# A change to a kernel

A Trainium2 kernel in Tile. Each change is traced through the code before it is run; then its result is given, and at the end why.

## The inputs

From the reference program:

~~~python
D_MODEL = 2048
BATCH = 1
SEQ = 512
DEPTH = 1
CHUNK = 64
HEAD_DIM = 128
N_HEADS_SB = 8
N_HEADS_FOX = 8
W_SB = N_HEADS_SB * HEAD_DIM
W_FOX = N_HEADS_FOX * HEAD_DIM
MIX_WIDTH = W_SB + W_FOX
IN_COLS = 3 * W_SB + 3 * W_FOX + N_HEADS_FOX
D_FF = 4 * D_MODEL
Q_BLOCK = 128
EPS = 1e-6
kernel_name = "hybrid_stickbreaking_fox_block"
_drawn_inputs = setup_inputs
def setup_inputs(seed: int = 0) -> dict:
    key = jax.random.key(seed)
    ks = jax.random.split(key, 12)
    f32 = jnp.float32
    x = jax.random.normal(ks[0], (BATCH, SEQ, D_MODEL), f32)
    g_attn = 1.0 + 0.05 * jax.random.normal(ks[1], (DEPTH, D_MODEL), f32)
    w_in = jax.random.normal(ks[2], (DEPTH, D_MODEL, IN_COLS), f32) * D_MODEL ** -0.5
    b_f = jax.random.uniform(ks[3], (DEPTH, N_HEADS_FOX), f32, 1.0, 4.0)
    g_out_sb = 1.0 + 0.05 * jax.random.normal(ks[4], (DEPTH, W_SB), f32)
    g_out_fox = 1.0 + 0.05 * jax.random.normal(ks[5], (DEPTH, W_FOX), f32)
    w_out = jax.random.normal(ks[6], (DEPTH, MIX_WIDTH, D_MODEL), f32) * MIX_WIDTH ** -0.5
    g_mlp = 1.0 + 0.05 * jax.random.normal(ks[7], (DEPTH, D_MODEL), f32)
    w_up = jax.random.normal(ks[8], (DEPTH, D_MODEL, D_FF), f32) * D_MODEL ** -0.5
    w_down = jax.random.normal(ks[9], (DEPTH, D_FF, D_MODEL), f32) * D_FF ** -0.5
    g_final = 1.0 + 0.05 * jax.random.normal(ks[10], (D_MODEL,), f32)
    return {"x": x, "g_attn": g_attn, "w_in": w_in, "b_f": b_f,
            "g_out_sb": g_out_sb, "g_out_fox": g_out_fox, "w_out": w_out,
            "g_mlp": g_mlp, "w_up": w_up, "w_down": w_down, "g_final": g_final}
def setup_inputs(seed=0):
    import zlib
    import numpy as np
    out = dict(_drawn_inputs(seed))
    spreads = {}
    factors = {}
    for name, (base, spread) in spreads.items():
        noise = np.random.default_rng([zlib.crc32(name.encode()), seed]).standard_normal(out[name].shape)
        drawn = base * np.exp(spread * noise) if base else spread * noise
        out[name] = __import__('jax').numpy.asarray(drawn.astype(out[name].dtype))
    for name, factor in factors.items():
        out[name] = (out[name] * factor).astype(out[name].dtype)
    return out
~~~

## The kernel

This version passes the check below. Parts that the changes do not touch are left out, as marked.

~~~python
from contextlib import ExitStack
import concourse.bass as bass
import concourse.tile as tile
from concourse import mybir
from concourse._compat import with_exitstack
from concourse.masks import make_identity
F32 = mybir.dt.float32
F32R = mybir.dt.float32r
AF = mybir.ActivationFunctionType
ALU = mybir.AluOpType
PSUM = bass.MemoryType.PSUM
P = 128
NT = 512
TB = NT // P
D = 2048
KC = D // P
NH = 8
DFF = 4 * D
EPS = 1e-6
SCALE = P ** -0.5
NEG = -1.0e30
WSB = NH * P
O1 = 6 * WSB
NU = DFF // P // 2
OFF_Q = [896, 1024, 512, 0]
OFF_T = [0, 512, 1024, 896]
@with_exitstack
def block_kernel(ctx, tc, x, g_attn, w_in, b_f, g_out_sb, g_out_fox, w_out, g_mlp, w_up, w_down, g_final, y):
    nc = tc.nc
    pe, act, dve, pool, sp = nc.tensor, nc.scalar, nc.vector, nc.gpsimd, nc.sync
    x = x[0]
    y = y[0]
    w_in, w_out, w_up, w_down = w_in[0], w_out[0], w_up[0], w_down[0]
    cp = ctx.enter_context(tc.tile_pool(name="const", bufs=1))
    wp = ctx.enter_context(tc.tile_pool(name="w", bufs=3))
    cp.tile([P, 96], F32, name="pad0")
    pad = ctx.enter_context(tc.tile_pool(name="pad", bufs=1, side="right"))
    pad.tile([P, 120], F32, name="pad2")
    mixp_cm = tc.tile_pool(name="mix", bufs=1, side="right", reuse_waits="tile")
    mixp = mixp_cm.__enter__()
    mixed = mixp.tile([P, 2 * NH, NT], F32, name="mixed")
    up_cm = tc.tile_pool(name="u", bufs=1, side="right", reuse_waits="tile")
    up = up_cm.__enter__()
    dp = ctx.enter_context(tc.tile_pool(name="dp", bufs=1, space=bass.MemoryType.DRAM))
    acc_cm = tc.tile_pool(name="acc", bufs=4, space=PSUM, reuse_waits="tile")
    acc = acc_cm.__enter__()
    lows, last_heads = [None], [None] * 5
    def split(hi, lo, src, scale=None):
        if scale is None:
            ins = act.copy(hi, src)
            lows[0] = dve.tensor_tensor(lo, src, hi.bitcast(F32), op=ALU.subtract)
        else:
            ins = act.mul(hi, src, scale)
            lows[0] = dve.scalar_tensor_tensor(lo, src, scale, hi.bitcast(F32), op0=ALU.mult, op1=ALU.subtract)
        return ins
    more_parts, turn = [], [0]
    def hi_lo(n):
        turn[0] += 1
        i = turn[0] % (3 + len(more_parts))
        if i >= 3:
            return [w[:, :n] for w in more_parts[i - 3]()]
        return [wp.tile([P, 2 * NT], F32R, tag=f"w{c}", name=f"w{c}")[:, :n] for c in "hl"]
    def load_w(src, a, b):
        raw = wp.tile([P, a, b], F32, tag="wraw", name="wraw")
        src = src if isinstance(src, list) else [src]
        for i, r in enumerate(src):
            n = b // len(src)
            sp.dma_start(raw[:, :, i * n:(i + 1) * n], r)
        out = []
        per = min(a, 2 * NT // b)
        for i in range(0, a, per):
            hi, lo = (w.rearrange("p (a b) -> p a b", a=per) for w in hi_lo(per * b))
            split(hi, lo, raw[:, i:i + per, :])
            out += [(hi[:, j, :], lo[:, j, :]) for j in range(per)]
        return out
    def mm3(out, sh, sl, mh, ml, first, last):
        pe.matmul(out, sh, mh, start=first, stop=False, skip_group_check=True)
        pe.matmul(out, sh, ml, start=False, stop=False, skip_group_check=True)
        return pe.matmul(out, sl, mh, start=False, stop=last, skip_group_check=True)
    def rsqrt(out, v, a, b):
        act.activation(a, v, AF.Ln)
        act.activation(a, a, AF.Exp, scale=-0.5)
        dve.scalar_tensor_tensor(b, a, -0.5, v, op0=ALU.mult, op1=ALU.mult)
        dve.tensor_tensor(b, b, a, op=ALU.mult)
        dve.scalar_tensor_tensor(out, b, 1.5, a, op0=ALU.add, op1=ALU.mult)
    def row_rstd(ss, name):
        v = cp.tile([P, TB], F32, name=name + "v")
        dve.tensor_reduce(v, ss, axis=mybir.AxisListType.X, op=ALU.add)
        dve.tensor_scalar(v, v, 1.0 / D, EPS, op0=ALU.mult, op1=ALU.add)
        a = cp.tile([P, TB], F32, name=name + "a")
        b = cp.tile([P, TB], F32, name=name + "b")
        rsqrt(v, v, a, b)
        return v
    def along_free(trp, r, wide):
        for t in range(TB):
            dve.tensor_copy(wide[:, t * P:(t + 1) * P], r[:, t:t + 1].to_broadcast([P, P]))
        ps = trp.tile([P, NT], F32, tag="tr", name="trb")
        for t in range(TB):
            pe.transpose(ps[:, t * P:(t + 1) * P], wide[:, t * P:(t + 1) * P], ident)
        return ps
    def u_tile(c):
        return tuple(up.tile([P, NT], F32R, tag=f"u{p}{c}", name=f"u{p}") for p in "hl")
    ident = cp.tile([P, P], F32, name="ident")
    make_identity(nc, ident)
    g_rows = cp.tile([KC, P], F32, name="g_rows")
    act.dma_start(g_rows, g_attn[0].rearrange("(h p) -> h p", p=P))
    act.preload_act_table_set("natural_log_exp_and_others")
    g_in = cp.tile([P, KC], F32, name="g_in")
    g_rest = cp.tile([P, KC + 2 * NH], F32, name="g_rest")
    g_up, g_sb, g_fx = g_rest[:, :KC], g_rest[:, KC:KC + NH], g_rest[:, KC + NH:]
    bf = cp.tile([P, NH], F32, name="bf")
    cp.tile([P, 16], F32, name="pad1")
    sums = cp.tile([P, TB, 4], F32, name="ss1")
    ss1, last_sum, before_last = sums[:, :, :2], sums[:, 0, 2:3], sums[:, 1, 2:3]
    ss2 = cp.tile([P, TB, 4], F32, name="ss2")
    ss3 = cp.tile([P, TB, 4], F32, name="ss3")
    wsums = dp.tile([P, NH // 2, 4, 2, 2, NT], F32, name="wsums")
    whigh = dp.tile([P, NH // 2, 2, 2, NT], F32, name="whigh")
    A_ORDER = (1, 4, 5, 6, 2, 7, 3)
    ROOMS = [f"f{c}{p}" for c in "hl" for p in A_ORDER]
    EARLY = [ROOMS[i] for i in (0, 1, 2, 3, 12, 13, 6, 7)]
    form1 = ctx.enter_context(tc.tile_pool(name="form1", bufs=1, reuse_waits="tile"))
    with tc.tile_pool(name="att", bufs=1, side="right", reuse_waits="tile") as at:
        utri = at.tile([P, P], F32R, name="utri")
        onesr = at.tile([P, P], F32R, name="onesr")
        h4 = [[form1.tile([P, 4, NT], F32R, tag=EARLY[2 * i + j], name=f"h{c}{i}") for j, c in enumerate("HL")] for i in range(KC // 4)]
        hH, hL = ([h4[k // 4][c][:, k % 4, :] for k in range(KC)] for c in range(2))
        xq = x.rearrange("(t p) c -> p t c", p=P)
        def transpose_x(k, trp):
            c, i = divmod(k, 4)
            ps = trp.tile([P, NT], F32, tag="tr", name="tr")
            for t in range(TB):
                pe.transpose(ps[:, t * P:(t + 1) * P], mixed[:, 4 * c + t, i * P:(i + 1) * P], ident)
            return split(hH[k], hL[k], ps, g_in[:, k:k + 1])
        def accumulate_v(c0, m, steps, prepare=None, more=None):
            per = NT // m
            banks = [acc.tile([P, NT], F32, tag="acc", name="accv") for _ in range(2 if more is not None else TB // per)]
            if more is not None:
                banks += [more.tile([P, NT], F32, tag="more", name="accm") for _ in range(2)]
            ps = [banks[t // per][:, t % per * m:(t % per + 1) * m] for t in range(TB)]
            k1 = 0
            for step in steps:
                k0, k1 = k1, k1 + step
                if prepare is not None:
                    prepare(k0, step)
                w = load_w([w_in[k0 * P:(k0 + step) * P, c:c + m // len(c0)].rearrange("(a p) c -> p a c", p=P) for c in c0],
                           step, m)
                for t in range(TB):
                    ts = slice(t * P, (t + 1) * P)
                    for i in range(step):
                        k = k0 + i
                        mm3(ps[t], hH[k][:, ts], hL[k][:, ts], *w[i], k == 0 and t % per == 0, k == KC - 1)
            return ps
        def take_v(ps, pairs=1):
            vs = [tuple(at.tile([P, TB, 2 * P], F32R, tag=f"v{c}", name=f"v{c}", bufs=3) for c in "hl") for _ in range(pairs)]
            for t in range(TB):
                for i, (vh, vl) in enumerate(vs):
                    split(vh[:, t, :], vl[:, t, :], ps[t][:, i * 2 * P:(i + 1) * 2 * P], r1[:, t:t + 1])
                    last_heads[2] = lows[0]
            return vs
        def project_q(c0, c, rb):
            ps = acc.tile([P, NT], F32, tag="acc", name="accq")
            step = 8
            for k0 in range(0, KC, step):
                w = load_w(w_in[k0 * P:(k0 + step) * P, c0:c0 + P].rearrange("(a p) c -> p a c", p=P), step, P)
                for i in range(step):
                    k = k0 + i
                    mm3(ps, *w[i], hH[k], hL[k], k == 0, k == KC - 1)
            f = at.tile([P, NT], F32, tag="uh4", name="qf")
            dve.tensor_tensor(f, ps, rb, op=ALU.mult)
            hi, lo = u_tile(c)
            split(hi, lo, f)
            return hi, lo
        def wide(name, dt=F32):
            return at.tile([P, 1280], dt, tag=name, name=name)
        def scores(q, k):
            s = atp.tile([P, 1536], F32, tag="s", name="s")
            for i in (3, 2, 0, 1):
                n = (i + 1) * P
                qs = slice(i * P, (i + 1) * P)
                mm3(s[:, OFF_Q[i]:OFF_Q[i] + n], q[0][:, qs], q[1][:, qs], k[0][:, :n], k[1][:, :n], i != 0, True)
            return s[:, :1280]
        def rows(w):
            return [w[:, OFF_Q[i]:OFF_Q[i] + (i + 1) * P] for i in range(TB)]
        def causal(w, op, fill):
            for d, n in ((w[:, P:1280].rearrange("p (a b) -> p a b", b=384)[:, :, 256:], 3), (w[:, 896:1024], 1)):
                pool.affine_select(out=d, in_=d, compare_op=op, fill=fill, base=0,
                                   pattern=[[0, n], [-1, P]] if n > 1 else [[-1, P]], channel_multiplier=1)
        def weigh(h, v, hc, w, gv, left=2):
            pt = atp.tile([P, 1536], F32, tag="s", name="pt")
            for j in range(TB):
                for i in range(j, TB):
                    last_heads[3] = pe.transpose(pt[:, OFF_T[j] + (i - j) * P:OFF_T[j] + (i - j + 1) * P],
                                 w[:, OFF_Q[i] + j * P:OFF_Q[i] + (j + 1) * P], ident)
            ph, pl = wide("ph", F32R), wide("pl", F32R)
            split(ph, pl, pt[:, :1280])
            hs = slice(hc * P, (hc + 1) * P)
            if left == 0:
                oq = atp.tile([P, 1536], F32, tag="s", name="oq")
                o, q = oq[:, :NT], oq[:, NT:2 * NT]
            else:
                o, q = atp.tile([P, NT], F32, tag="o", name="o"), None
            for j in range(TB):
                n = NT - j * P
                js = slice(OFF_T[j], OFF_T[j] + n)
                last_heads[0] = mm3(o[:, j * P:], v[0][:, j, hs], v[1][:, j, hs], ph[:, js], pl[:, js], j == 0, j == TB - 1)
            if left == 0:
                os_, ra = (at.tile([P, NT], F32, name=f"{c}_last") for c in ("os", "ra"))
            else:
                os_ = at.tile([P, NT], F32, tag="ul4", name="os")
                ra = at.tile([P, NT], F32, tag="uh5", name="ra")
            if left == 1:
                n1 = at.tile([P, 2 * NT], F32, tag="vh", name="n1", bufs=3)
                n2 = at.tile([P, 2 * NT], F32R, tag="vl", name="n2", bufs=3)
            else:
                n1, n2 = wide("ph"), wide("pl", F32R)
            sq, va = n1[:, :NT], n1[:, NT:2 * NT]
            sh, sl = n2[:, :NT], n2[:, NT:2 * NT]
            act.activation(sq, o, AF.Square)
            act.copy(os_, o)
            split(sh, sl, sq)
            if q is None:
                q = atp.tile([P, NT], F32, tag="o", name="ssq")
            pe.matmul(q, onesr, sh, start=True, stop=False)
            last_heads[1] = pe.matmul(q, onesr, sl, start=False, stop=True)
            dve.tensor_scalar(va, q, 1.0 / P, EPS, op0=ALU.mult, op1=ALU.add)
            rsqrt(va, va, ra, sq)
            dve.scalar_tensor_tensor(mixed[:, h, :], os_, gv, va, op0=ALU.mult, op1=ALU.mult)
        def attend_sb(h, v, hc, q, k):
            s = scores(q, k)
            w = wide("w")
            act.activation(w, s, AF.Abs)
            act.activation(w, w, AF.Exp, scale=-1.0)
            act.activation(w, w, AF.Ln, bias=1.0)
            dve.scalar_tensor_tensor(w, s, 0.0, w, op0=ALU.max, op1=ALU.add)
            causal(w, ALU.is_gt, 0.0)
            for r in rows(w):
                dve.tensor_tensor_scan(r[:, ::-1], r[:, ::-1], r[:, ::-1], 0.0, op0=ALU.add, op1=ALU.max)
            dve.tensor_tensor(w, s, w, op=ALU.subtract)
            act.activation(w, w, AF.Exp)
            causal(w, ALU.is_gt, 0.0)
            weigh(h, v, hc, w, g_sb[:, h:h + 1], NH - 1 - h)
        def attend_fox(h, v, hc, q, k):
            ck = atp.tile([P, NT], F32, tag="o", name="ck")
            pe.matmul(ck, nsel[:, h, :], ckT, start=True, stop=True)
            cb = at.tile([P, NT], F32, tag="ul5", name="cb")
            act.copy(cb, ck)
            s = scores(q, k)
            w = wide("w")
            for i, r in enumerate(rows(s)):
                dve.scalar_tensor_tensor(rows(w)[i], r, cq[:, i, h:h + 1], cb[:, :(i + 1) * P], op0=ALU.add, op1=ALU.add)
            causal(w, ALU.is_ge, NEG)
            ml = at.tile([P, P], F32, tag="ml", name="ml")
            mx, l = ml[:, :TB], ml[:, 16:16 + TB]
            for i, r in enumerate(rows(w)):
                dve.tensor_reduce(mx[:, i:i + 1], r, axis=mybir.AxisListType.X, op=ALU.max)
            dve.tensor_scalar(mx, mx, -1.0, None, op0=ALU.mult)
            for i, r in enumerate(rows(w)):
                act.activation(r, r, AF.Exp, bias=mx[:, i:i + 1], accum_out=l[:, i:i + 1])
            dve.reciprocal(l, l)
            for i, r in enumerate(rows(w)):
                dve.tensor_scalar(r, r, l[:, i:i + 1], None, op0=ALU.mult)
            weigh(NH + h, v, hc, w, g_fx[:, h:h + 1])
        o0 = 3 * WSB
        order = [NH + h for h in (6, 7, 0, 1, 2, 3, 4, 5)] + list(range(NH))
        def v_columns(h):
            return 2 * WSB + h * P if h < NH else o0 + 2 * WSB + (h - NH) * P
        with tc.tile_pool(name="tr0", bufs=2, space=PSUM) as trp:
            def columns(out, v, n):
                ps = trp.tile([P, NT], F32, tag="tr", name="trg")
                pe.transpose(ps[:, :n], v, ident[:n, :n])
                dve.tensor_copy(out, ps[:, :n])
            def column_vectors(out, *rows):
                n = sum(r.shape[0] for r in rows)
                v = at.tile([n, P], F32, tag="rows", name="rows")
                i = 0
                for r in rows:
                    act.dma_start(v[i:i + r.shape[0], :], r)
                    i += r.shape[0]
                columns(out, v, n)
            X_AT = {0: 1, 1: 1, 2: 2, 4: 2, 6: 2, 8: 4, 12: 4}
            xb = mixed.rearrange("p (c t) n -> p c t n", t=TB)
            def prepare(k, step):
                if k in X_AT:
                    c, i = divmod(k, 4)
                    sp.dma_start(mixed[:, 4 * c:4 * c + 4, i * P:(i + X_AT[k]) * P], xq[:, :, k * P:(k + X_AT[k]) * P])
                if k == 0:
                    columns(g_in, g_rows, KC)
                for j in range(k, k + step):
                    last = transpose_x(j, trp)
                    if j >= KC // 2:
                        for t in range(TB):
                            for c in (0, 2):
                                if j == (KC // 2 + t if c == 0 else KC - 1):
                                    with tc.issue_after(last.ins):
                                        junk = wide("ph")[:, :2 * NT].rearrange("p (a b) -> p a b", a=2)
                                        act.activation(junk, xb[:, c:c + 2, t, :], AF.Square,
                                                       accum_out=ss1[:, t, c // 2:c // 2 + 1])
            ps = accumulate_v([v_columns(order[0])], 2 * P + NH, [1, 1] + [2] * 7, prepare, trp)
            column_vectors(g_rest, *(g[0].rearrange("(h p) -> h p", p=P) for g in (g_mlp, g_out_sb, g_out_fox)))
            act.dma_start(bf, b_f.to_broadcast([P, NH]))
            r1 = row_rstd(ss1, "r1")
            psr = along_free(trp, r1, at.tile([P, NT], F32, tag="uh4", name="rw"))
            rb = at.tile([P, NT], F32, name="rb")
            rbq = at.tile([P, NT], F32, name="rbq")
            act.copy(rb, psr)
            act.mul(rbq, psr, SCALE)
            s = at.tile([P, P], F32, tag="uh5", name="tri")
            pool.memset(s, 0.0)
            pool.affine_select(out=s, in_=s, compare_op=ALU.is_gt, fill=1.0, base=0, pattern=[[-1, P]], channel_multiplier=1)
            dve.tensor_copy(utri, s)
            one = at.tile([P, P], F32, tag="ul5", name="one")
            pool.memset(one, 1.0)
            dve.tensor_copy(onesr, one)
            nsel = at.tile([P, NH, P], F32R, name="nsel")
            sel = wide("w")[:, :NH * P].rearrange("p (a b) -> p a b", a=NH)
            pool.memset(sel, 0.0)
            for shift in (0, NH):
                pool.affine_select(out=sel, in_=sel, compare_op=ALU.not_equal, fill=-1.0, base=-shift,
                                   pattern=[[-1, NH], [0, P]], channel_multiplier=1)
            dve.tensor_copy(nsel, sel)
        with tc.tile_pool(name="attp", bufs=1, space=PSUM, reuse_waits="tile") as atp:
            fl = at.tile([P, TB, NH], F32, name="fl")
            chl = at.tile([P, TB, P], F32, name="chl")
            pool.memset(chl, 0.0)
            cr = at.tile([P, TB, NH], F32R, name="cr")
            cq = at.tile([P, TB, NH], F32, name="cq")
            lf = at.tile([P, TB, 2 * NH], F32R, name="lf")
            fe = at.tile([P, TB, NH], F32, name="fe")
            for t in range(TB):
                dve.scalar_tensor_tensor(fl[:, t, :], ps[t][:, 2 * P:], r1[:, t:t + 1], bf, op0=ALU.mult, op1=ALU.add)
            vs = take_v(ps)
            act.activation(fe, fl, AF.Abs)
            act.activation(fe, fe, AF.Exp, scale=-1.0)
            act.activation(fe, fe, AF.Ln, bias=1.0)
            dve.scalar_tensor_tensor(fl, fl, 0.0, fe, op0=ALU.min, op1=ALU.subtract)
            split(lf[:, :, :NH], lf[:, :, NH:], fl)
            cps = atp.tile([P, TB, 2 * NH], F32, tag="o", name="cps")
            for t in range(TB):
                for i in range(t + 1):
                    pe.matmul(cps[:, t, :], utri if i == t else onesr, lf[:, i, :], start=(t == 0 and i == 0),
                              stop=(i == t), skip_group_check=True)
            act.copy(cq, cps[:, :, :NH])
            dve.tensor_tensor(cq, cq, cps[:, :, NH:], op=ALU.add)
            act.copy(cr, cq)
            dve.tensor_copy(chl[:, :, :NH], cr.bitcast(F32))
            dve.tensor_tensor(chl[:, :, NH:2 * NH], cq, cr.bitcast(F32), op=ALU.subtract)
            cT = atp.tile([P, NT], F32, tag="o", name="cT")
            for t in range(TB):
                pe.transpose(cT[:, t * P:(t + 1) * P], chl[:, t, :], ident)
            ckT = at.tile([P, NT], F32R, name="ckT")
            act.copy(ckT, cT)
            def sums_of_weights(m):
                b = mixed[:, :NH].rearrange("p (q a) n -> p q (a n)", a=2)
                sp.dma_start(b.rearrange("p (s j) c -> p s j c", s=2),
                             w_out[2 * m * P:2 * (m + 1) * P].rearrange("(s p) (j c) -> p s j c", s=2, j=2))
                b11, b12, b21, b22 = (b[:, i] for i in range(4))
                dve.tensor_tensor(b11, b12, b11, op=ALU.subtract)
                dve.tensor_tensor(b12, b22, b12, op=ALU.subtract)
                dve.tensor_tensor(b22, b22, b11, op=ALU.subtract)
                dve.tensor_tensor(b21, b21, b22, op=ALU.subtract)
                t12 = b[:, ::3, :NT]
                hi = at.tile([P, 2, NT], F32R, tag="thi", name="thi")
                act.copy(hi, t12)
                dve.tensor_tensor(t12.bitcast(F32R), t12, hi.bitcast(F32), op=ALU.subtract)
                sp.dma_start(whigh[:, m // 2, :, m % 2], hi.bitcast(F32))
                sp.dma_start(wsums[:, m // 2, :, :, m % 2], b.rearrange("p q (d c) -> p q d c", d=2))
            for n in range(0, 2 * NH, 2):
                def project(i):
                    h = order[n + i]
                    e = (o0 if h >= NH else 0) + h % NH * P
                    return project_q(e, 2 * i, rbq), project_q(e + WSB, 2 * i + 1, rb)
                def attend(i, qk):
                    h = order[n + i]
                    with tc.high_priority():
                        (attend_fox if h >= NH else attend_sb)(h % NH, v, i, *qk)
                qk = [project(0), project(1)]
# ... lines 378 to 380 left out
                if n == 2 * NH - 2:
                    ps = accumulate_v([v_columns(order[n])], 2 * P, [4] * 4)
                    with tc.high_priority():
                        vs = take_v(ps)
                elif n % 4 == 2:
# ... lines 386 to 392 left out
    form2 = ctx.enter_context(tc.tile_pool(name="form2", bufs=1, reuse_waits="tile"))
    class form:
        @staticmethod
        def tile(*args, tag, **kwargs):
            return (form1 if tag in EARLY else form2).tile(*args, tag=tag, **kwargs)
    G_ORDER = (1, 2, 6, 5, 7, 3, 4)
    G = {p: [form.tile([P, NH, 2 * P], F32R, tag=ROOMS[2 * i + c], name=f"g{p}") for c in range(2)]
         for i, p in enumerate(G_ORDER)}
    F = {p: [None, None] for p in A_ORDER}
    def f_parts(p, a):
        t_ = F[p][a // 2 % 2]
        return [t_[:, c, a // 4 * 2 + a % 2, :] for c in range(2)]
    PAIRS = (0, 1, 4, 5, 6, 7, 2, 3)
    sm = ctx.enter_context(tc.tile_pool(name="sm", bufs=2, reuse_waits="tile"))
    xp_cm = tc.tile_pool(name="xp", bufs=1, reuse_waits="tile")
    xp = xp_cm.__enter__()
    ops, turns = ExitStack(), ExitStack()
    trp = turns.enter_context(tc.tile_pool(name="tr1", bufs=2, space=PSUM, side="right", reuse_waits="tile"))
    xd = [dp.tile([P, TB, NT], F32, name=f"xd{n}") for n in range(4)]
    def a_form(p, c, out, s=None):
        a11, a21, a12, a22 = (c[:, :, i, j:j + 2 * P] for i in range(2) for j in (0, 2 * P))
        s = a22 if s is None else s
        if p == 5:
            dve.tensor_tensor(s, a21, a22, op=ALU.add)
        if p == 6:
            dve.tensor_tensor(s, s, a11, op=ALU.subtract)
        if p == 7:
            dve.tensor_tensor(a21, a11, a21, op=ALU.subtract)
        if p == 3:
            dve.tensor_tensor(a12, a12, s, op=ALU.subtract)
        split(*out, {1: a11, 2: a12, 5: s, 6: s, 4: a22, 7: a21, 3: a12}[p])
    class Unit:
        def __init__(self, u):
            self.u = u
            cols = slice(2 * u * P, 2 * (u + 1) * P)
            rows_ = w_up.rearrange("(a i p) f -> i p a f", i=2, p=P)
            self.rows = rows_[0][:, :, cols], rows_[1][:, :, cols]
            self.b = []
            if u >= 2:
                self.load(0)
                self.load(1)
            self.A = None
        def load(self, i):
            raw = rw.tile([P, KC // 2, 2 * P], F32, tag="rw", name="wu")
            sp.dma_start(raw, self.rows[i])
            self.b.append([raw[:, :, j * P:(j + 1) * P] for j in range(2)])
# ... lines 439 to 451 left out
        def multiply(self, p, parts):
            hi, lo = parts
            if self.A is None:
                self.C, self.A, self.B = (ups.tile([P, NT], F32, tag=c, name=f"ps{c}")[:, :2 * P] for c in "cab")
            ps = {1: self.A, 6: self.A, 7: self.A, 4: self.A, 2: self.B, 5: self.C, 3: self.C}[p]
            for a in PAIRS:
                ins = mm3(ps, hi[:, a, :], lo[:, a, :], *f_parts(p, a), a == PAIRS[0] and p in (1, 2, 5), a == PAIRS[-1])
            return ins
        def product(self, p):
            self.multiply(p, self.parts(p))
            self.finish(p)
        def finish(self, p):
            if p == 2:
                if self.u % 2 == 0:
                    hidden[0] = (sg[0].tile([P, 2, 2, NT], F32, tag="c", name="c", bufs=2) if self.u else
                                 rw.tile([P, 2, 2, NT], F32, tag="rw", name="c"))
# ... lines 468 to 470 left out
            if p in (1, 6, 7):
                self.m = sm.tile([P, 2 * P], F32, tag="m6" if p == 6 else "m", name=f"s{p}", bufs=2 if p == 6 else 1)
# ... lines 473 to 487 left out
    aps, bps, cps = (ops.enter_context(tc.tile_pool(name=f"{c}ps", bufs=1, space=PSUM, reuse_waits="tile")) for c in "abc")
    A, B, C = (q.tile([P, 2, NT], F32, name=f"acco{c}") for c, q in zip("abc", (aps, bps, cps)))
    S_OF = xp.tile([P, NH, 2 * P], F32, tag="hr1", name="s12")
    out_rows = w_out.rearrange("(m s p) c -> s p m c", s=2, p=P)
    def g_form(p, *parts):
        for m0, m1 in parts:
            a_form(p, mixed[:, 2 * m0:2 * m1].rearrange("p (m s) n -> p m s n", s=2), [g[:, m0:m1, :] for g in G[p]])
    def parts_at(pool_, tag):
        t_ = pool_.tile([P, 2, 2 * NT], F32R, tag=tag, name="wx")
        return [t_[:, 0], t_[:, 1]]
    px_cm = tc.tile_pool(name="px", bufs=1, reuse_waits="tile")
    px = px_cm.__enter__()
    def out_piece(p, db, m0):
        hi, lo = (w.rearrange("p (a b) -> p a b", a=2) for w in hi_lo(2 * NT))
        made = db == 0 and p in (5, 6)
        if made:
            begun_ = sp.dma_start(hi.bitcast(F32), whigh[:, m0 // 2, p - 5])
# ... lines 505 to 509 left out
        ps = {2: B, 5: C, 3: C}.get(p, A)
        for t in range(2):
            ts = slice(t * P, (t + 1) * P)
            for i in range(2):
                mm3(ps[:, t, :], G[p][0][:, m0 + i, ts], G[p][1][:, m0 + i, ts], hi[:, i, :], lo[:, i, :],
                    m0 + i == 4 and p in (1, 5, 2), m0 + i == 3)
        return begun_
    def out_weights(p, db, m0):
        raw = wp.tile([P, 2, NT], F32, tag="wraw", name="wo")
        cols = slice(db * NT, (db + 1) * NT)
        if p in (1, 2, 3):
            i, j = {1: (0, 0), 2: (1, 0), 3: (1, 1)}[p]
            begun_ = sp.dma_start(raw, out_rows[i][:, m0:m0 + 2, j * 2 * NT:(j + 1) * 2 * NT][:, :, cols])
        else:
            begun_ = sp.dma_start(raw, wsums[:, m0 // 2, {5: 0, 7: 1, 4: 2, 6: 3}[p], db])
        return raw, begun_
    units, casts = [], [None]
    hr, quarter = [[None, None], [None, None]], {}
    def begin(t, j, db):
        if t + j + db == 0:
            quarter[t, j] = wp.tile([P, 2, NT], F32, tag="wraw", name="x2")
        else:
            quarter[t, j] = xp.tile([P, 2, NT], F32, tag="x2", name="x2", bufs=3)
        sp.dma_start(quarter[t, j], xq[:, 2 * t:2 * t + 2, (2 * j + db) * NT:(2 * j + db + 1) * NT])
    def take(p):
        for q, ps in {1: [((0, 0), A)], 5: [((1, 1), C)], 6: [((0, 1), A)], 2: [((0, 0), B)], 7: [((1, 1), A)],
                      3: [((0, 1), C)], 4: [((1, 0), A)]}[p]:
            for t in range(2) if p == 4 else [slice(0, 2)]:
                dve.tensor_tensor(quarter[q][:, t, :], quarter[q][:, t, :], ps[:, t, :], op=ALU.add)
    def turn_quarter(t0, j, db):
        n = 2 * j + db
        x_ = quarter[t0, j]
        if hr[db][j] is None:
            hr[db][j] = xp.tile([P, 2, 2, NT], F32, tag=f"hr{j}", name="hr")
        for a in range(2):
            tr = trp.tile([P, 2, 2 * P], F32, tag="tr", name="tr1")
            for i in range(2):
                for t in range(2):
                    pe.transpose(tr[:, i, t * P:(t + 1) * P], x_[:, t, (2 * a + i) * P:(2 * a + i + 1) * P], ident)
            for i in range(2):
                k = 4 * n + 2 * a + i
# ... lines 551 to 554 left out
    def take_squares():
        t0, n, x_ = squares.pop(0)
        for t in range(2):
            act.activation(x_[:, t, :], x_[:, t, :], AF.Square, accum_out=ss2[:, 2 * t0 + t, n:n + 1])
    def left_form(p, db, j):
        if F[p][db] is None:
            F[p][db] = form.tile([P, 2, 4, 2 * P], F32R, tag=f"f{'hl'[db]}{p}", name=f"f{p}")
        a_form(p, hr[db][j], [F[p][db][:, c, 2 * j:2 * j + 2, :] for c in range(2)])
    for db in range(2):
        if db == 1:
            begin(0, 0, db)
        else:
            for p in (1, 2):
                g_form(p, (4, 8), (0, 2), (2, 3))
            with tc.issue_after(last_heads[2].ins):
                for p in (4, 5):
                    g_form(p, (4, 8), (0, 2), (2, 3))
            out_piece(1, 0, 4)
            with tc.issue_after(last_heads[3].ins):
                out_piece(1, 0, 6)
            with tc.issue_after(last_heads[2].ins):
                with tc.issue_after(last_heads[0].ins):
                    out_piece(1, 0, 0)
                    out_piece(2, 0, 4)
                with tc.issue_after(last_heads[1].ins):
                    out_piece(2, 0, 6)
                    out_piece(2, 0, 0)
# ... lines 582 to 586 left out
        for i, p in enumerate(G_ORDER):
            if db == 0 and p == 6:
                more_parts.append(lambda: parts_at(px, "px"))
            for m0 in (2,) if db == 0 and p in (1, 2) else (4, 6, 0, 2):
                ins = out_piece(p, db, m0)
                if db == 0 and p == 6 and m0 == 6:
                    with tc.issue_after(ins.ins):
                        begin(0, 1, db)
                if db == 0 and p == 5 and m0 == 4:
                    with tc.issue_after(ins.ins):
                        begin(1, 1, db)
                if db == 0 and p in (6, 5) and m0 != 4:
                    with tc.issue_after(last_heads[4].ins):
                        g_form({6: 7, 5: 3}[p], {6: (4, 8), 0: (0, 2), 2: (2, 4)}[m0])
            if db == 0 and p == 3:
                mixp_cm.__exit__(None, None, None)
                rw = ctx.enter_context(tc.tile_pool(name="rw", bufs=5, side="right", reuse_waits="tile"))
            if db == 1 and p in (2, 5, 7, 3):
                u, k = divmod((2, 5, 7, 3).index(p), 2)
                with tc.issue_after(ins.ins):
                    if k == 0:
                        units.append(Unit(u))
                    units[u].load(k)
            if db == 0 and p == 5:
                more_parts.pop()
                px_cm.__exit__(None, None, None)
            if db == 1 and p == 2:
                begin(0, 1, db)
                begin(1, 1, db)
# ... lines 616 to 622 left out
            if len(squares) > 0:
                with tc.issue_after(casts[0].ins):
                    take_squares()
            if p in (2, 7, 3):
                turn_quarter(*{2: (0, 0), 7: (1, 1), 3: (0, 1)}[p], db)
            if db == 1 and p == 6:
                left_form(1, 1, 0)
            if db == 1 and p == 3:
                left_form(1, 1, 1)
                for j in range(2):
# ... lines 633 to 640 left out
    ups_cm = tc.tile_pool(name="ups", bufs=2, space=PSUM, reuse_waits="tile")
    ups = ups_cm.__enter__()
    GROUPS = [(0, 3), (3, 3)] + [(u, 4) for u in range(6, NU - 2, 4)]
    ufd, at_unit = {}, {}
    for u0, n in GROUPS:
        ufd[u0, n] = {p: dp.tile([P, 2, n, 2 * P], F32, name=f"ufd{p}_{u0}") for p in range(1, 8)}
        for j in range(n):
            at_unit[u0 + j] = (u0, n), j
    usd = [dp.tile([P, 2, 2, NT], F32, name=f"usd{u}") for u in range(2)]
    def store_form(p, c, u):
        st = wp.tile([P, 2, 2, 2 * P], F32R, tag="wraw", name="st")
        a_form(p, c, (st[:, 0], st[:, 1]))
        (g0, j0), (g1, j1) = (at_unit[u + i] for i in range(2))
        if g0 == g1:
            sp.dma_start(ufd[g0][p][:, :, j0:j0 + 2, :], st.bitcast(F32))
        else:
            for i, (g, j) in enumerate(((g0, j0), (g1, j1))):
                sp.dma_start(ufd[g][p][:, :, j, :], st[:, :, i, :].bitcast(F32))
    def store_last(u, h):
        st = wp.tile([P, 2, NT], F32R, tag="wraw", name="su")
        split(st[:, 0], st[:, 1], hidden[0][:, u, h])
        sp.dma_start(usd[u][:, :, h, :], st.bitcast(F32))
    ORDER = (1, 5, 2, 6, 3, 7, 4)
    UF_AT = dict(zip(ORDER, (1, 5, 6, 2, 7, 4, 3)))
    SUM_AT = dict(zip(ORDER[1:], (1, 5, 6, 2, 7, 4)))
    QUADS = [[2, 3], [4, 7]]
    M, uf = {}, {}
    def x2(t, n):
        return M[QUADS[t // 2][n // 2]][:, t % 2, n % 2, :]
    def load_uf(p, group):
        uf[p] = form.tile([P, 2, group[1], 2 * P], F32R, tag=f"fh{UF_AT[p]}", name=f"uf{p}")
        sp.dma_start(uf[p].bitcast(F32), ufd[group][p])
    def load_b(group, db):
        u0, n = group
        rows_ = w_down[2 * u0 * P:2 * (u0 + n) * P].rearrange("(u s p) c -> s p u c", s=2, p=P)
        b = []
        for s in range(2):
            for j in range(2):
                t_ = rw.tile([P, n, NT], F32, tag="rw", name="wd")
                c0 = j * 2 * NT + db * NT
                sp.dma_start(t_, rows_[s][:, :, c0:c0 + NT])
                b.append(t_)
        return b
    def second(p, b, db, n, first):
# ... lines 685 to 694 left out
        ps = M1[db] if p == 1 else dps.tile([P, 2, NT], F32, tag="dps", name="accd")
        for u0 in range(0, n, 2):
# ... lines 697 to 699 left out
            for t in range(2):
                ts = slice(t * P, (t + 1) * P)
                for u in range(m):
                    mm3(ps[:, t, :], uf[p][:, 0, u0 + u, ts], uf[p][:, 1, u0 + u, ts], hi[:, u, :], lo[:, u, :],
                        u0 + u == 0 and (first or p != 1), u0 + u == n - 1)
        if p == 1:
            return
        if first:
            if p not in M:
                M[p] = form.tile([P, 2, 2, NT], F32, tag=f"fl{SUM_AT[p]}", name=f"m{p}")
# ... lines 710 to 712 left out
    def add_residual(p, db):
        t0, j = {2: (0, 0), 3: (0, 1), 4: (1, 0), 7: (1, 1)}[p]
        r = wp.tile([P, 2, NT], F32, tag="wraw", name="xr")
        sp.dma_start(r, xd[2 * j + db][:, 2 * t0:2 * t0 + 2, :])
        for t in range(2):
            act.mul(r[:, t], r[:, t], v2[:, 2 * t0 + t:2 * t0 + t + 1])
        dve.tensor_tensor(M[p][:, :, db, :], M[p][:, :, db, :], r, op=ALU.add)
        if p == 7:
            dve.tensor_tensor(M[4][:, :, db, :], M[4][:, :, db, :], r, op=ALU.subtract)
    hidden = {}
    todo, sg = [], []
    old = None
    ins = units[0].multiply(1, begun[0])
    with tc.issue_after(ins.ins):
        turn_quarter(1, 0, 1)
    units[0].multiply(2, begun[1])
# ... lines 729 to 734 left out
    for p in (5, 6, 7, 4, 3):
        for j in range(2):
            units[j].product(p)
            q = {5: 6, 6: 7, 7: 3}.get(p)
            if q is not None:
                with tc.issue_after(lows[0].ins):
                    if (q, j) != (6, 0):
                        left_form(q, 1, 1 - j)
    while squares:
        take_squares()
    v2 = cp.tile([P, TB], F32, name="v2")
    dve.tensor_reduce(v2, ss2, axis=mybir.AxisListType.X, op=ALU.add)
    dve.tensor_scalar(v2, v2, 1.0 / D, EPS, op0=ALU.mult, op1=ALU.add)
    ev = cp.tile([P, TB], F32, name="ev")
    dve.scalar_tensor_tensor(ev, v2, EPS, v2, op0=ALU.mult, op1=ALU.mult)
    xp_cm.__exit__(None, None, None)
    hx = ctx.enter_context(tc.tile_pool(name="hx", bufs=1, reuse_waits="tile"))
    more_parts.append(lambda: parts_at(hx, "hx"))
    sg_cm = tc.tile_pool(name="sg", bufs=1, reuse_waits="tile")
    sg.append(sg_cm.__enter__())
    turns.close()
    mps_cm = tc.tile_pool(name="mps", bufs=1, space=PSUM, side="right", reuse_waits="tile")
    mps = mps_cm.__enter__()
    M1 = [mps.tile([P, 2, NT], F32, name="m1_0")]
    todo += [(q, hidden[0], 0) for q in A_ORDER]
    for u in range(2, NU + 1):
# ... lines 761 to 767 left out
        for i, (who, p) in enumerate(((new, 1), (old, 4), (new, 5), (new, 6), (old, 3), (new, 2), (new, 7))):
            if who is None:
                continue
            who.product(p)
            if todo and i in (0, 2, 4, 5):
                store_form(*todo.pop(0))
            if p == 3 and who.u % 2 == 1 and who.u < NU - 2:
                todo += [(q, who.pair, who.u - 1) for q in A_ORDER]
        old = new
    ups_cm.__exit__(None, None, None)
    mps2_cm = tc.tile_pool(name="mps2", bufs=1, space=PSUM, side="right", reuse_waits="tile")
    M1.append(mps2_cm.__enter__().tile([P, 2, NT], F32, name="m1_1"))
    dps_cm = tc.tile_pool(name="dps", bufs=2, space=PSUM, reuse_waits="tile")
# ... lines 781 to 783 left out
    def last_weights(n, at_):
        raw = rw.tile([P, 4, NT], F32, tag="rw", name="wl")
        f = 2 * (NU - 2)
        sp.dma_start(raw, w_down[f * P:(f + 4) * P, n * NT:(n + 1) * NT].rearrange("(a p) c -> p a c", p=P))
        for u in range(2):
            t_ = at_[u]([P, 2, 2, NT], f"ws{n}_{u}")
            ws[n, u] = (t_[:, 0], t_[:, 1])
            split(t_[:, 0], t_[:, 1], raw[:, 2 * u:2 * u + 2, :])
    def in_form(p):
        return lambda shape, name: form.tile(shape, F32R, tag=f"fh{UF_AT[p]}", name=name)
    def last_hidden(u, *tiles):
        us[u] = []
        for i in range(2):
            t_ = tiles[i]([P, 2, NT], f"us{u}_{i}")
            sp.dma_start(t_.bitcast(F32), usd[u][:, :, i, :])
            us[u].append((t_[:, 0], t_[:, 1]))
# ... lines 800 to 802 left out
    for g, group in enumerate(GROUPS):
        last = g == len(GROUPS) - 1
        for db in range(2):
            if last and db == 1:
                in_w = lambda shape, name: wp.tile(shape, F32R, tag="wraw", name=name)
                last_hidden(0, in_w, in_w)
                last_weights(0, [lambda shape, name, i=i: spare.tile(shape, F32R, name=name) for i in range(2)])
            b = b_first if g + db == 0 else load_b(group, db)
            for i, p in enumerate(ORDER):
                if g + db + i:
                    second(p, b, db, group[1], g == 0)
                if db == 1 and not last:
                    load_uf(p, GROUPS[g + 1])
                if g == 1 and jobs and i % 2 == 0:
                    jobs.pop(0)()
                if g > 2 and pieces and i == 2:
                    add_residual(*pieces.pop(0))
                if last and db == 1 and p == 6:
                    first_ready = lows[0]
        if g == 1:
            sg_cm.__exit__(None, None, None)
            spare = ctx.enter_context(tc.tile_pool(name="spare", bufs=1, reuse_waits="tile"))
    last_low = lows[0]
    both = form.tile([P, 2, 2, NT], F32R, tag=f"fh{UF_AT[1]}", name="us1")
    last_hidden(1, *(lambda shape, name, i=i: both[:, i] for i in range(2)))
    def closing(db, *sums):
        for o, a, b_ in sums:
            dve.tensor_tensor(*(M1[db] if i == 1 else M[i][:, :, db, :] for i in (o, a, b_)), op=ALU.add)
    def last_product(t, n, pool_, tag):
        ts = slice(t * P, (t + 1) * P)
        ps = pool_.tile([P, NT], F32, tag=tag, name="acce")
        parts = [slice(0, NT)] if (t, n) != (TB - 1, 3) else [slice(0, 2 * P), slice(2 * P, NT)]
        for j, cols in enumerate(parts):
            for i in range(4):
                wh, wl = ws[n, i // 2]
                mm3(ps[:, cols], *(h[:, ts] for h in us[i // 2][i % 2]), wh[:, i % 2, cols], wl[:, i % 2, cols],
                    i == 0 and j == 0, i == 3)
        order_ = ExitStack()
        for j, cols in enumerate(parts):
            x2_ = x2(t, n)[:, cols]
            ins = dve.tensor_tensor(x2_, x2_, ps[:, cols], op=ALU.add)
            junk = spare.tile([P, NT], F32, tag="junk", name="junk3")
            act.activation(junk[:, cols], x2_, AF.Square, accum_out=last_sum if j else ss3[:, t, n:n + 1])
            if len(parts) == 1:
                pool.tensor_tensor(x2_, x2_, gf[:, n * NT:(n + 1) * NT], op=ALU.mult)
            else:
                scaled = dve.tensor_tensor(last_piece[:, cols], x2_, gf[:, n * NT:(n + 1) * NT][:, cols], op=ALU.mult)
                order_.enter_context(tc.issue_after(scaled.ins))
        order_.close()
        return ins
    def mean_square(t, tile):
        v, c = tile, 4 if t < TB - 1 else 3
        dve.tensor_reduce(v, ss3[:, t, :c], axis=mybir.AxisListType.X, op=ALU.add)
        dve.tensor_scalar(v, v, 1.0 / D, ev[:, t:t + 1], op0=ALU.mult, op1=ALU.add)
    def last_row(t):
        v, a, b_ = (cp.tile([P, 1], F32, name=f"{c}3{t}") for c in "vab")
# ... lines 859 to 876 left out
        else:
# ... lines 878 to 883 left out
            for n, q in ((3, sp), (1, act), (0, sp), (2, act)):
                q.dma_start(rows_[:, n * NT:(n + 1) * NT], m[n])
    with tc.issue_after(first_ready.ins):
        closing(0, (2, 2, 1), (6, 6, 1))
    with tc.issue_after(last_low.ins):
        last_weights(1, [in_form(5), in_form(2)])
        closing(1, (2, 2, 1), (6, 6, 1))
# ... lines 891 to 896 left out
    tps = ctx.enter_context(tc.tile_pool(name="tps", bufs=4, space=PSUM, reuse_waits="tile"))
    acc = ctx.enter_context(tc.tile_pool(name="acc2", bufs=4, space=PSUM, reuse_waits="tile"))
    gf = form.tile([P, D], F32, tag="fl3", name="gf")
    sp.dma_start(gf, g_final.unsqueeze(0).to_broadcast([P, D]))
    act.mul(gf, gf, -0.5)
    last_piece = spare.tile([P, NT], F32, name="last")
# ... lines 903 to 910 left out
    for t in range(2, TB):
        for n in range(4):
            ins = last_product(t, n, *banks[n % 2])
            if (t, n) == (TB - 1, 2):
                mean_square(t, before_last)
        with tc.issue_after(ins.ins):
            last_row(t)
_INS = ["x", "g_attn", "w_in", "b_f", "g_out_sb", "g_out_fox", "w_out", "g_mlp", "w_up", "w_down", "g_final"]
_OUTS = [((1, 512, 2048), "float32")]
def kernel(**inputs):
# ... lines 921 to 927 left out
    for name in _INS:
        a = _np.ascontiguousarray(inputs[name])
        arrays[f"in_{name}_dram"] = a
        args.append(nc.dram_tensor(f"in_{name}_dram", a.shape, _mybir.dt.from_np(a.dtype), kind="ExternalInput").ap())
    for i, (shape, dtype) in enumerate(_OUTS):
        dt = _mybir.dt.from_np(_np.dtype(dtype))
        args.append(nc.dram_tensor(f"out_{i}_dram", shape, dt, kind="ExternalOutput").ap())
    with _tile.TileContext(nc, schedule_with_timeline_sim=True) as tc:
        block_kernel(tc, *args)
    r = _run(nc, [arrays], core_ids=[0])
# ... lines 938 to 940 left out
~~~

## The check

Each version is built for the chip and then run in the instruction-level simulator with its race detector on. The run must end, and the outputs must be finite and agree with the reference within bounds. A version can fail by a data race, a semaphore race, a deadlock, NaN or inf, wrong values, a read of memory that it has not written, or a refusal by the build. The simulator fills memory that was never written with NaN and refuses most reads of bytes that still belong to an earlier tile. Tile gives a tile its slot at its first write; tiles of one tag take their slots in the order in which the code first writes them, while other ready work may be reordered; a deadlock over slots is found when the kernel is built. The race detector takes semaphore waits and drains, with what follows from them, as order. Queue order serves between TensorE's matmuls and transposes, except in the row-tile case below; on another engine it does not order a compute instruction's write after an earlier compute instruction's read, whatever the distance. It also counts as data races, when nothing orders them, two engines on one PSUM bank and 32-partition quadrant, reads included; two matmuls from different row tiles of one tiling mode into one bank and quadrant; and two Pool instructions in which different Q7 cores both read or both write the same 16 partitions, the cores being counted from each operand's start partition. A wait on an engine's compute instruction covers its earlier compute instructions. Most reads of SBUF or PSUM bytes last written under another tensor's name are refused, padding included.

## Change 1, to the kernel above

~~~diff
--- before.py
+++ after.py
@@ -126,11 +126,12 @@
         h4 = [[form1.tile([P, 4, NT], F32R, tag=EARLY[2 * i + j], name=f"h{c}{i}") for j, c in enumerate("HL")] for i in range(KC // 4)]
         hH, hL = ([h4[k // 4][c][:, k % 4, :] for k in range(KC)] for c in range(2))
         xq = x.rearrange("(t p) c -> p t c", p=P)
+        first_chunk, turned = [None], [None]
         def transpose_x(k, trp):
             c, i = divmod(k, 4)
             ps = trp.tile([P, NT], F32, tag="tr", name="tr")
             for t in range(TB):
-                pe.transpose(ps[:, t * P:(t + 1) * P], mixed[:, 4 * c + t, i * P:(i + 1) * P], ident)
+                turned[0] = pe.transpose(ps[:, t * P:(t + 1) * P], mixed[:, 4 * c + t, i * P:(i + 1) * P], ident)
             return split(hH[k], hL[k], ps, g_in[:, k:k + 1])
         def accumulate_v(c0, m, steps, prepare=None, more=None):
             per = NT // m
@@ -149,7 +150,9 @@
                     ts = slice(t * P, (t + 1) * P)
                     for i in range(step):
                         k = k0 + i
-                        mm3(ps[t], hH[k][:, ts], hL[k][:, ts], *w[i], k == 0 and t % per == 0, k == KC - 1)
+                        ins = mm3(ps[t], hH[k][:, ts], hL[k][:, ts], *w[i], k == 0 and t % per == 0, k == KC - 1)
+                if k0 == 0:
+                    first_chunk[0] = ins
             return ps
         def take_v(ps, pairs=1):
             vs = [tuple(at.tile([P, TB, 2 * P], F32R, tag=f"v{c}", name=f"v{c}", bufs=3) for c in "hl") for _ in range(pairs)]
@@ -280,20 +283,32 @@
                 columns(out, v, n)
             X_AT = {0: 1, 1: 1, 2: 2, 4: 2, 6: 2, 8: 4, 12: 4}
             xb = mixed.rearrange("p (c t) n -> p c t n", t=TB)
+            idle = trp.tile([P, NT], F32, tag="more", name="idle")
+            def idle_turns(n):
+                for _ in range(n):
+                    pe.transpose(idle[:, :P], ident, ident)
             def prepare(k, step):
                 if k in X_AT:
                     c, i = divmod(k, 4)
                     sp.dma_start(mixed[:, 4 * c:4 * c + 4, i * P:(i + X_AT[k]) * P], xq[:, :, k * P:(k + X_AT[k]) * P])
                 if k == 0:
+                    idle_turns(7)
                     columns(g_in, g_rows, KC)
                 for j in range(k, k + step):
-                    last = transpose_x(j, trp)
+                    if j == 1:
+                        with tc.issue_after(first_chunk[0].ins):
+                            last = transpose_x(j, trp)
+                    else:
+                        last = transpose_x(j, trp)
+                if k == 0:
+                    with tc.issue_after(turned[0].ins):
+                        idle_turns(3)
                     if j >= KC // 2:
                         for t in range(TB):
                             for c in (0, 2):
                                 if j == (KC // 2 + t if c == 0 else KC - 1):
                                     with tc.issue_after(last.ins):
-                                        junk = wide("ph")[:, :2 * NT].rearrange("p (a b) -> p a b", a=2)
+                                        junk = wide("w")[:, :2 * NT].rearrange("p (a b) -> p a b", a=2)
                                         act.activation(junk, xb[:, c:c + 2, t, :], AF.Square,
                                                        accum_out=ss1[:, t, c // 2:c // 2 + 1])
             ps = accumulate_v([v_columns(order[0])], 2 * P + NH, [1, 1] + [2] * 7, prepare, trp)
~~~

### Trace

1. The diff, hunk by hunk:
 - `first_chunk, turned = [None], [None]`: two Python cells, no memory.
 - `transpose_x`: `turned[0] = pe.transpose(...)` keeps the instruction handle; operands unchanged.
 - `accumulate_v`: `ins = mm3(...)`, and `if k0 == 0: first_chunk[0] = ins` after the t loop; operands unchanged.
 - `idle = trp.tile([P, NT], F32, tag="more", name="idle")`: a third tile on tag `more` of `tr0` (`bufs=2`), one PSUM bank each; `idle_turns(n)` transposes `ident` into `idle[:, :P]`.
 - `prepare`: `idle_turns(7)` before `columns`; `transpose_x(1)` issued after `first_chunk[0]`; a new `if k == 0:` with `idle_turns(3)` after `turned[0]`.
 - The junk tile of the squares moves from tag `ph` to tag `w`.

2. PSUM space. `acc` has `bufs=4` on tag `acc`, four banks. `tr0` has tags `tr` and `more`, two slots each, four banks. The sum is 8 of 8, and `idle` adds a tile to a tag, not a tag. SBUF growth: tag `w` already exists at 1280 fp32 for `sel` and `attend_*`, so none.

3. Do three tiles on the two `more` slots lock up? With m = 2·128 + 8 = 264, per = 512 // 264 = 1, so the banks are two `accv` and two `accm`, and `ps[2]`, `ps[3]` are the `accm` tiles. Their `tile()` calls precede `prepare`, but slots go by first write. First writes in code order: `idle` in `idle_turns(7)` at k = 0, then `accm` 0 by the t = 2 matmul of chunk 0, then `accm` 1 at t = 3. `idle` holds slot 0, `accm` 0 takes slot 1, `accm` 1 needs slot 0 back. The last use of `idle` is `idle_turns(3)`, in `prepare(0, 1)`, ahead of every chunk 0 matmul. It follows `turned[0]`, the last transpose of k = 0, which waits on the x load and `ident`. None of these waits on `accm` 1, so there is no cycle.

4. Do stale bits from `idle` spoil `accm` 1? Its first matmul is k = 0 with `t % per == 0`, so `start` is true. The Trainium skill's PSUM page says such a matmul clears the written-bits over the bank and the quadrants it writes, then overwrites; M = 128 covers all four quadrants. TensorE matmuls start and complete in program order by that page, and no other engine touches `idle`. The bank arrives clean for columns 0 to 263, the only ones read.

5. Operands of the idle transposes: `ident` in SBUF is both input and identity, written by `make_identity` near the top under the same name, so Tile's dependency covers it. The output is PSUM fp32 from fp32, 128 columns, inside one bank. It is never read, so nothing consumes it unwritten.

6. `issue_after(first_chunk[0].ins)` at j == 1: is the handle set? Steps are `[1, 1] + [2] * 7`. Trip 0: `prepare(0, 1)` runs j = 0 and takes the else branch; the matmuls then run and `first_chunk[0]` becomes the last t = 3 `mm3`. Trip 1: `prepare(1, 1)` runs j = 1 with that handle. The edge goes from an earlier TensorE instruction to later ones, and chunk 0 needs only `hH[0]`, `hL[0]`. No cycle. Later `accumulate_v` calls overwrite `first_chunk[0]`, but nothing reads it then.

7. Which block now owns the squares? The inserted line `if k == 0:` sits at the depth of `for j in range(k, k + step):`, so it ends that loop. Its body begins with `with tc.issue_after(turned[0].ins):` one level in. The untouched line `if j >= KC // 2:` has that same depth as the `with`, and before the edit that depth was the body of the j loop. It is therefore now the second statement under `if k == 0:`. Python accepts this; `j` keeps the loop's last value.

8. Running it by hand:
 - k = 0, step = 1: j ends at 0; `0 >= 8` is false; no square.
 - k = 1: `if k == 0` is false; nothing.
 - k = 8, step = 2: j is 8 then 9; formerly j = 8 emitted the square for t = 0, c = 0 and j = 9 that for t = 1. Now k is not 0; nothing.
 - k = 14, step = 2: formerly j = 15 emitted c = 2 for t = 0..3. Now nothing.
 So none of the eight `act.activation(..., AF.Square, accum_out=ss1[:, t, c // 2:c // 2 + 1])` instructions is traced. The junk tag change is in dead code.

9. Does anything else write those bytes? `sums = cp.tile([P, TB, 4], F32, name="ss1")` and `ss1` is `sums[:, :, :2]`. The other views are `last_sum` = `sums[:, 0, 2:3]` and `before_last` = `sums[:, 1, 2:3]`, disjoint columns used only for the last rows at the end. No printed line clears `sums`. The removed instructions were the sole printed writers of columns 0 and 1, and the left-out blocks that could touch attention come after this point in the program.

10. The first read is immediately after `accumulate_v`: `r1 = row_rstd(ss1, "r1")` issues `dve.tensor_reduce(v, ss, ...)` over [128, 4, 2] values that no instruction has written. The tile has not even had its first write, since `last_sum` comes far later, so it has no contents of its own when read. That is a read of unwritten memory on every schedule. Were the read let through, the simulator's NaN fill would pass through `rsqrt` into `r1`, then `rb`, `rbq`, `fl` and every v head, so NaN would be the consequence, not the first event.

11. Weighing. The idle turns, the `more` slots and the ordering edges close by steps 3 to 6. The lost squares are certain and met before any attention head starts: the reduction over `ss1` reads bytes never written. The forecast is an uninitialised read at `row_rstd`, with NaN as the less likely label for the same fault.

Verdict before the run: it reads memory that it has not written, or goes out of bounds (chance of passing: 2 in 100).

### Result

The version read memory that it had not written, or went out of bounds.

~~~text
RuntimeError: Attempt to read data for sbuf tensor ss1_90 (id: 12) accessed memory that's uninitialized
~~~

## Trying a fix

Steps 7 and 8 found this fault. The message's ss1_90 (id: 12) is `sums`, named ss1, read first by `row_rstd(ss1, "r1")`. The repair is to return the squares to the j loop and keep `idle_turns(3)` after it.

~~~diff
--- before.py
+++ after.py
@@ -301,7 +301,4 @@
                     else:
                         last = transpose_x(j, trp)
-                if k == 0:
-                    with tc.issue_after(turned[0].ins):
-                        idle_turns(3)
                     if j >= KC // 2:
                         for t in range(TB):
@@ -312,4 +309,7 @@
                                         act.activation(junk, xb[:, c:c + 2, t, :], AF.Square,
                                                        accum_out=ss1[:, t, c // 2:c // 2 + 1])
+                if k == 0:
+                    with tc.issue_after(turned[0].ins):
+                        idle_turns(3)
             ps = accumulate_v([v_columns(order[0])], 2 * P + NH, [1, 1] + [2] * 7, prepare, trp)
             column_vectors(g_rest, *(g[0].rearrange("(h p) -> h p", p=P) for g in (g_mlp, g_out_sb, g_out_fox)))
~~~

The j loop again traces eight squares, which fill columns 0 and 1 of `sums` for every t before the reduction. Their junk tiles now really use tag `w`, ahead of `sel` and at its existing size, so SBUF does not grow. The last use of `idle` still precedes chunk 0, which frees its slot for the second `accm`. The swapped `more` slots under `attp` are the remaining risk, a small one. Chance of passing: 90 in 100.

The patched version passed the check.

The run confirms that with the squares back in the j loop the kernel passes the build and the simulator; the patched version was not run on a chip. The patch cures the fault: it restores the missing writers and adds no order of its own. It gives up nothing of the change, since the idle turns, the ordering edges and the junk tile on tag `w` all stay. None of these was tested alone.

## Why change 1 failed

The rule that decides is that memory never written may not be read by an instruction such as this `tensor_reduce`; it comes from the check. The loss of the writers comes from the code. Before the change, `if j >= KC // 2:` stood in the body of the j loop, so all eight squares were traced ahead of `row_rstd(ss1, "r1")`. A chip would be harmed too (not run): by the code, `r1`, which scales q, k, v and the gates, would come from leftover SBUF bytes.

The trace in hindsight. The forecast of the trace was right. Steps 7 to 10 decided it. Recounted: four squares for c = 0 at j = 8, 9, 10, 11 and four for c = 2 at j = 15, eight in all; m = 264, per = 1, and the eight PSUM banks also hold. Step 10's "immediately" passes over `column_vectors` and the load of `bf`, neither of which touches `ss1`. Step 9's "sole printed writers" leaned on left-out blocks coming later; the result agrees. Steps 3 to 6, on the third `more` tile and the ordering edges, are not contradicted: the patched version keeps those lines and passes, which settles them for the build and the simulator only. The junk tag change, dead code in the failing version, is live in the patched one.

To carry over. When an edit puts a new `if` at loop depth inside a nested body, check which unchanged, deeper lines below it now belong to that `if`, and run them by hand for the trips that used to execute them, above all where they are the only writers of an accumulator output.
